# A change to a kernel

A Trainium2 kernel in Tile for eight cores. Each change is traced through the code before it is run; then its result is given, and at the end why.

## The inputs

From the reference program:

~~~python
D_MODEL = 1024
BATCH = 1
SEQ = 2048
DEPTH = 1
HEAD_DIM = 64
N_HEADS_A = 8
N_KV_A = 2
N_HEADS_B = 8
D_A = N_HEADS_A * HEAD_DIM
D_KV_A = N_KV_A * HEAD_DIM
D_B = N_HEADS_B * HEAD_DIM
D_MIX = D_A + D_B
D_IN = D_A + 2 * D_KV_A + 3 * D_B
D_FF = 4 * D_MODEL
D_PLE = 256
GRID_W = 64
ROPE_THETA = 10000.0
ROPE_HALF = HEAD_DIM // 2
Q_BLOCK = 128
DILATED_PATTERNS = ((128, 1), (512, 4), (2048, 16))
N_BUCKETS = 32
MAX_DISTANCE = 1024
EPS = 1e-6
NEG_BIG = -1e30
kernel_name = "hymba_axial_gqa_dilated_swa_encoder_layer"
_drawn_inputs = setup_float32
def setup_float32(seed: int = 0) -> dict:
    key = jax.random.key(0)
    ks = jax.random.split(key, 20)
    nrm = lambda k, shape, scale: jax.random.normal(k, shape, jnp.float32) * scale
    gain = lambda k, shape: 1.0 + 0.05 * jax.random.normal(k, shape, jnp.float32)
    return {
        "x": nrm(ks[0], (BATCH, SEQ, D_MODEL), 1.0),
        "p": nrm(ks[1], (DEPTH, BATCH, SEQ, D_PLE), 1.0),
        "w_in": nrm(ks[2], (DEPTH, D_MODEL, D_IN), D_MODEL ** -0.5),
        "g_attn_pre": gain(ks[3], (DEPTH, D_MODEL)),
        "g_q": gain(ks[4], (DEPTH, HEAD_DIM)),
        "g_k": gain(ks[5], (DEPTH, HEAD_DIM)),
        "g_out_a": gain(ks[6], (DEPTH, D_A)),
        "g_out_b": gain(ks[7], (DEPTH, D_B)),
        "w_out": nrm(ks[8], (DEPTH, D_MIX, D_MODEL), D_MIX ** -0.5),
        "g_attn_post": gain(ks[9], (DEPTH, D_MODEL)),
        "rel_bias": nrm(ks[10], (N_BUCKETS, N_HEADS_B), 0.5),
        "g_mlp_pre": gain(ks[11], (DEPTH, D_MODEL)),
        "w_ff1": nrm(ks[12], (DEPTH, D_MODEL, D_FF), D_MODEL ** -0.5),
        "w_ff2": nrm(ks[13], (DEPTH, D_FF, D_MODEL), D_FF ** -0.5),
        "g_mlp_post": gain(ks[14], (DEPTH, D_MODEL)),
        "g_ple": gain(ks[15], (DEPTH, D_MODEL)),
        "w_ple_gate": nrm(ks[16], (DEPTH, D_MODEL, D_MODEL), D_MODEL ** -0.5),
        "w_ple_proj": nrm(ks[17], (DEPTH, D_PLE, D_MODEL), D_PLE ** -0.5),
    }
def setup_float32(seed=0):
    import zlib
    import numpy as np
    out = dict(_drawn_inputs(seed))
    spreads = {}
    factors = {'g_ple': 23.875}
    for name, (base, spread) in spreads.items():
        noise = np.random.default_rng([zlib.crc32(name.encode()), seed]).standard_normal(out[name].shape)
        drawn = base * np.exp(spread * noise) if base else spread * noise
        out[name] = __import__('jax').numpy.asarray(drawn.astype(out[name].dtype))
    for name, factor in factors.items():
        out[name] = (out[name] * factor).astype(out[name].dtype)
    return out
def setup_inputs():
    return {k: jnp.asarray(v).astype(jnp.bfloat16) for k, v in setup_float32(0).items()}
~~~

## The kernel

This version passes the check below. Parts that the changes do not touch are left out, as marked.

~~~python
import contextlib
import math
import ml_dtypes
import numpy as np
import concourse.bass as bass
from concourse import mybir
BF = mybir.dt.bfloat16
F32 = mybir.dt.float32
ACT = mybir.ActivationFunctionType
ALU = mybir.AluOpType
AX = mybir.AxisListType
GROUPS = [list(range(8))]
EPS = 1e-6
# ... lines 14 to 40 left out
    return sel
def _rope():
    t = np.arange(2048)
    inv = (10000.0 ** (-np.arange(16, dtype=np.float32) / 16)).astype(np.float32)
# ... lines 45 to 51 stand in the diff
    x = ins["x"]
    dve, act, gps, pe, sp = nc.vector, nc.scalar, nc.gpsimd, nc.tensor, nc.sync
    c_ident = nc.inline_tensor(np.eye(128).astype(ml_dtypes.bfloat16), name="c_ident")
    c_sel = nc.inline_tensor(_bias_select().astype(ml_dtypes.bfloat16), name="c_sel")
    c_rope = nc.inline_tensor(_rope(), name="c_rope")
# ... lines 57 to 63 stand in the diff
        small = es.enter_context(tc.tile_pool(name="small", bufs=4))
        ffw = es.enter_context(tc.tile_pool(name="ffw", bufs=1))
        def bank(tag, shape, dtype=F32):
            return ps.tile(shape, dtype, tag=tag, name=tag, bufs=1)
        def unit(shape, dtype=F32):
            return ps.tile(shape, dtype, tag="u", name="u", bufs=2)
# ... lines 70 to 72 left out
        att = es_att.enter_context(tc.tile_pool(name="att", bufs=1, side="right"))
        es_proj = contextlib.ExitStack()
        early = es_proj.enter_context(tc.tile_pool(name="early", bufs=1))
        work = es_proj.enter_context(tc.tile_pool(name="work", bufs=2))
        w_in = ins["w_in"][0].rearrange("(k p) c -> p k c", p=128)
        xo = const.tile([128, 2, 1024], BF, name="xo")
# ... lines 79 to 81 left out
        sp.dma_start(out=w_kv[:], in_=w_in[:, :, 512:768])
        gcol = const.tile([128, 3, 8], BF, name="gcol")
        act.dma_start(out=gcol[:, 2], in_=ins["g_attn_pre"][0].rearrange("(k p) -> p k", p=128))
        ident = const.tile([128, 128], BF, name="ident")
        act.dma_start(out=ident[:], in_=c_ident[:, :])
        pid = sp.partition_id()
        kvh = pid // 4
        gqk = early.tile([128, 2, 64], BF, name="gqk")
# ... lines 90 to 99 stand in the diff
            o = bank("b", [128, 512])
            for _ in range(n):
                pe.matmul(o[:, 0:cols], lhsT=idle[:, 0:128], rhs=idle[:, 0:cols], start=True, stop=True)
        warm(10, 512)
        eps1 = const.tile([128, 2], F32, name="eps1")
        dve.memset(eps1[:, 0:1], EPS)
        dve.memset(eps1[:, 1:2], 64 * EPS)
        mhalf = const.tile([128, 1], F32, name="mhalf")
        dve.memset(mhalf[:], -0.5)
# ... lines 109 to 116 stand in the diff
                eng.tensor_mul(
                    out=t1[:, :, 32 * h : 32 * h + 32], in0=src[:, :, 0:32],
                    in1=g[:, :, 32 * h : 32 * h + 32].to_broadcast([128, n, 32]),
                )
            eng.tensor_mul(
                out=t2[:, :, 0:32], in0=src[:, :, 32:64], in1=gneg[:, which : which + 1, :].to_broadcast([128, n, 32])
            )
            eng.tensor_mul(out=t2[:, :, 32:64], in0=src[:, :, 32:64], in1=g[:, :, 0:32].to_broadcast([128, n, 32]))
        def norm_rope(v, t1, t2, shape, tag):
            sq = work.tile([128, *shape, 64], BF, name="sq" + tag)
            dve.tensor_mul(out=sq[:], in0=v, in1=v)
            s2 = small.tile([128, *shape], F32, name="s2" + tag)
            dve.tensor_reduce(out=s2[:], in_=sq[:], axis=AX.X, op=ALU.add)
            sf = s2[:].rearrange("p a b -> p (a b)") if len(shape) == 2 else s2[:]
            rsqrt(sf, sf, eps1[:, 1:2])
            a = work.tile([128, *shape, 64], BF, name="ra" + tag)
            b = work.tile([128, *shape, 64], BF, name="rb" + tag)
            e = (slice(None),) * (1 + len(shape))
            lo, hi = (*e, slice(0, 32)), (*e, slice(32, 64))
            dve.tensor_mul(out=a[:], in0=v, in1=t1)
            dve.tensor_mul(out=b[lo], in0=v[hi], in1=t2[lo])
# ... lines 138 to 147 stand in the diff
        kv_all = early.tile([128, 8, 520], BF, name="kv_all")
        dve.memset(kv_own[:, 256:520].rearrange("p (h t c) -> p t h c", h=2, t=2)[:, :, :, 64:66], 1.0)
        kv = bank("a", [128, 2, 256])
        cc = es_proj.enter_context(
            tc.collective(
                replica_groups=GROUPS, shared_outs=[*(e[:] for t in xT_all for e in t), kv_all[:]], sems=5
            )
        )
        def gather_x(t, e):
            dst = xT_all[t][e][:].rearrange("p r k c -> p r (k c)")
            sem = cc.sems[2 * t + e]
            inc = cc.remote_dma_broadcast_einops(
                dst, xT_own[t][e][:].rearrange("p k c -> p (k c)"), remote_sem=sem, repeat="R p f -> S p R f"
            )
            cc.wait_inc(sem, inc, acquire=[dst])
        xn, tps = [], []
        for t in T2:
            xn.append(work.tile([128, 1024], BF, name="xn"))
            ss = small.tile([128, 1], F32, name="ss")
# ... lines 167 to 172 stand in the diff
                pe.transpose(tps[t][k // 4][:, k % 4, :], xn[t][:, k * 128 : k * 128 + 128], ident[:])
            dve.tensor_tensor(
                out=xT_own[t][0][:], in0=tps[t][0][:], in1=gpre[:, 0:4].unsqueeze(2).to_broadcast([128, 4, 128]),
# ... lines 176 to 184 left out
        for t in T2:
            for k in range(8):
                pe.matmul(
                    kv[:, t, :], lhsT=xT_own[t][k // 4][:, k % 4, :], rhs=w_kv[:, k, :], start=k == 0, stop=k == 7
# ... lines 189 to 201 stand in the diff
        )
        act.copy(
            out=kv_own[:, 256:520].rearrange("p (h t c) -> p t h c", h=2, t=2)[:, :, :, 0:64],
# ... lines 205 to 211 left out
        for hh in T2:
            pe.transpose(tkk[:, hh, :], kvs[:, hh].rearrange("p t c -> p (t c)"), ident[:])
        dve.tensor_copy(out=kv_own[:, 0:256].rearrange("p (t c) -> p t c", t=2), in_=tkk[:])
        inc = cc.remote_dma_broadcast_einops(kv_all[:], kv_own[:], remote_sem=cc.sems[4], repeat="R p f -> S p R f")
# ... lines 216 to 232 stand in the diff
        for hh in T2:
            mp = bank("cd"[hh], [128, 512])
            pe.matmul(
                mp[:], lhsT=eb[:].to_broadcast([32, 128]), rhs=sel[:, hh * 512 : hh * 512 + 512],
                start=True, stop=True,
            )
# ... lines 239 to 252 stand in the diff
        md = mdram[:]
        sp.dma_start(out=m1[:], in_=bass.AP(md.tensor, md.offset + 127, [[1023, 128], [0, 4], [1, 256]]))
        sp.dma_start(out=m2[:], in_=bass.AP(md.tensor, md.offset + 384 + 127, [[1023, 128], [0, 4], [1, 256]]))
        sp.dma_start(out=m3[:], in_=bass.AP(md.tensor, md.offset + 768 + 127, [[1023, 128], [1, 128]]))
        w_out = w16("w_out")
        wo = ins["w_out"][0]
        sp.dma_start(out=w_out[0:64], in_=wo[0:512, :].rearrange("(h p) d -> p h d", p=64))
        sp.dma_start(out=w_out[64:128], in_=wo[512:1024, :].rearrange("(h p) d -> p h d", p=64))
        f1 = ins["w_ff1"][0].rearrange("(k p) f -> p k f", p=128)
        w_ff1 = []
        def load_ff1(c):
            w_ff1.append(w16("w_ff1"))
            for e in T2:
# ... lines 266 to 340 stand in the diff
        v2 = attb.tile([128, 4, 4, 66], BF, name="v2")
        v3 = attb.tile([128, 16, 66], BF, name="v3")
        vv = vdram[:].rearrange("(j p r) c -> r p j c", p=128, r=4)
        for rr in range(4):
            sp.dma_start(out=v2[:, rr], in_=vv[rr])
        sp.dma_start(out=v3[:], in_=vdram[:].rearrange("(p r) c -> p r c", r=16))
        go = const.tile([128, 8], BF, name="go")
        sp.dma_start(out=go[0:64], in_=ins["g_out_a"][0].rearrange("(h p) -> p h", p=64))
        sp.dma_start(out=go[64:128], in_=ins["g_out_b"][0].rearrange("(h p) -> p h", p=64))
        sp.dma_start(out=gcol[:, 0], in_=ins["g_mlp_pre"][0].rearrange("(k p) -> p k", p=128))
        sp.dma_start(out=gcol[:, 1], in_=ins["g_ple"][0].rearrange("(k p) -> p k", p=128))
# ... lines 352 to 362 stand in the diff
                b = t0 // 512
                m = min(n - c0, -(-((b + 1) * 512 - t0) // step))
                o = t0 - 512 * b
                pe.matmul(
                    ob[b][:, o : o + (m - 1) * step + 1 : step], lhsT=v, rhs=pt[:, c0 : c0 + m],
                    start=not started[b], stop=False, skip_group_check=True,
# ... lines 369 to 418 stand in the diff
                pe.transpose(tb[:, i // 2, i % 2, 0:65], obs[:, c0 : c0 + 128], ident[0:65, 0:65])
            rd = small.tile([128, 4, 2], F32, name="rd")
            dve.reciprocal(out=rd[:], in_=tb[:, :, :, 64])
# ... lines 422 to 426 left out
        late = es.enter_context(tc.tile_pool(name="late", bufs=1, reuse_waits="tile"))
        work = es.enter_context(tc.tile_pool(name="work2", bufs=2, reuse_waits="tile"))
        def mean_sq(src, n, dst, on_dve=False):
            junk = work.tile([128, 1024], BF, name="junk", bufs=1)
            j = junk[:, 0 : int(np.prod(src.shape[1:]))]
            if len(src.shape) == 3:
                j = j.rearrange("p (a b) -> p a b", a=src.shape[1])
            if on_dve:
                dve.scalar_tensor_tensor(j, src, 1 / n, src, ALU.mult, ALU.mult, accum_out=dst)
            else:
                act.activation(out=j, in_=src, func=ACT.Square, scale=n**-0.5, accum_out=dst)
        def transposed(src, tag):
            tp = bank(tag, [128, 8, 128], BF)
            for k in range(8):
                pe.transpose(tp[:, k, :], src[:, 128 * k : 128 * k + 128], ident[:])
            return tp
        def times_rows(dst, src, g):
            dve.tensor_tensor(out=dst, in0=src, in1=g.unsqueeze(2).to_broadcast([128, 8, 128]), op=ALU.mult)
        def mm512(o, lhsT, w, n, c):
            for k in range(n):
# ... lines 447 to 460 stand in the diff
            else:
                dve.scalar_tensor_tensor(v[:, 0:1], v[:, 0:1], bias, v[:, 1:2], ALU.add, ALU.add)
# ... lines 463 to 469 stand in the diff
        x3 = [late.tile([128, 8, 128], BF, name=f"x3{t}") for t in T2]
        fT = [late.tile([128, 32, 128], BF, name=f"fT{t}") for t in T2]
# ... lines 472 to 502 stand in the diff
                    for k in range(8):
                        pe.matmul(
                            pf[:, e, :], lhsT=w_ff1[f // 8][:, k, c0 : c0 + 128], rhs=x2[t][:, k, :],
# ... lines 506 to 516 stand in the diff
            for t in T2:
                for k in T2:
                    pe.transpose(tpp[:, t, k, :], po[:, t, 128 * k : 128 * k + 128], ident[:])
            dve.tensor_copy(out=poT[:], in_=tpp[:])
            for t in T2:
                for c in T2:
# ... lines 523 to 550 stand in the diff
        sp.dma_start(out=arrived[:], in_=yr[1][0:1, 0, 0:2])
        late2 = es.enter_context(tc.tile_pool(name="late2", bufs=1, side="right", reuse_waits="tile"))
        f2 = ins["w_ff2"][0].rearrange("(k p) d -> p k d", p=128)
        w_ff2 = []
        for c in range(4):
            w_ff2.append(late2.tile([128, 8, 1024], BF, name=f"w_ff2{c}") if c < 2 else w16("w_ff2"))
            for e in T2:
                sp.dma_start(
                    out=w_ff2[c][:, 4 * e : 4 * e + 4, :], in_=f2[:, 8 * c + 4 * e : 8 * c + 4 * e + 4, :]
# ... lines 560 to 594 stand in the diff
                sem = cc.sems[c if t == 0 else 2 + c]
                inc = cc.remote_dma_broadcast_einops(
                    every[t][:, :, cs], fin[t][:, cs], remote_sem=sem, repeat="R p f -> S p R f"
                )
                cc.wait_inc(sem, inc, acquire=[every[t][:, :, cs]])
# ... lines 600 to 610 stand in the diff
~~~

## The check

Each version is built for the chip and then run in the instruction-level simulator with its race detector on. The run must end, and the outputs must be finite and agree with the reference within bounds. A version can fail by a data race, a semaphore race, a deadlock, NaN or inf, wrong values, a read of memory that it has not written, or a refusal by the build. The simulator fills memory that was never written with NaN and refuses most reads of bytes that still belong to an earlier tile. Tile gives a tile its slot at its first write; tiles of one tag take their slots in the order in which the code first writes them, while other ready work may be reordered; a deadlock over slots is found when the kernel is built. The race detector takes semaphore waits and drains, with what follows from them, as order. Queue order serves between TensorE's matmuls and transposes, except in the row-tile case below; on another engine it does not order a compute instruction's write after an earlier compute instruction's read, whatever the distance. It also counts as data races, when nothing orders them, two engines on one PSUM bank and 32-partition quadrant, reads included; two matmuls from different row tiles of one tiling mode into one bank and quadrant; and two Pool instructions in which different Q7 cores both read or both write the same 16 partitions, the cores being counted from each operand's start partition. A wait on an engine's compute instruction covers its earlier compute instructions. Most reads of SBUF or PSUM bytes last written under another tensor's name are refused, padding included.

## Change 1, to the kernel above

~~~diff
--- before.py
+++ after.py
@@ -45,7 +45,9 @@
     ang = np.concatenate(
         [(t // 64)[:, None] * inv, (t % 64)[:, None] * inv], axis=-1
     ).astype(np.float32)
-    return (8 * np.concatenate([np.cos(ang), np.sin(ang)], -1)).astype(ml_dtypes.bfloat16)
+    tab = 8 * np.concatenate([np.cos(ang), np.sin(ang)], -1)
+    tab = tab.reshape(16, 128, 64).transpose(1, 0, 2).reshape(128, 1024)
+    return np.ascontiguousarray(tab).astype(ml_dtypes.bfloat16)
 def kernel(tc, ins, outs):
     nc = tc.nc
     out = outs[0]
@@ -57,7 +59,7 @@
     act.preload_act_table_set("natural_log_exp_and_others")
     T2 = range(2)
     with contextlib.ExitStack() as es:
-        es.enter_context(tc.manual_schedule(engines={mybir.EngineType.SP}))
+        es.enter_context(tc.manual_schedule())
         const = es.enter_context(tc.tile_pool(name="const", bufs=1))
         ps = es.enter_context(tc.psum_pool(name="ps", bufs=1))
         dram = es.enter_context(tc.tile_pool(name="dram", bufs=1, space=bass.MemoryType.DRAM))
@@ -90,10 +92,13 @@
         act.dma_start(out=gqk[:, 0], in_=ins["g_q"][0].partition_broadcast(128))
         act.dma_start(out=gqk[:, 1], in_=ins["g_k"][0].partition_broadcast(128))
         rown = early.tile([128, 2, 64], BF, name="rown")
-        sp.dma_start(out=rown[:], in_=c_rope[bass.ds(pid * 256, 256), :].rearrange("(t p) c -> p t c", p=128))
+        sp.dma_start(out=rown[:].rearrange("p t c -> p (t c)"), in_=c_rope[:, bass.ds(pid * 128, 128)])
         w_sb = early.tile([128, 8, 256], BF, name="w_sb")
-        for j, col in enumerate([pid * 64, pid * 64 + 1792, pid * 64 + 768, pid * 64 + 1280]):
-            sp.dma_start(out=w_sb[:, :, j * 64 : j * 64 + 64], in_=w_in[:, :, bass.ds(col, 64)])
+        cols = [pid * 64, pid * 64 + 1792, pid * 64 + 768, pid * 64 + 1280]
+        for j in T2:
+            sp.dma_start(out=w_sb[:, :, j * 64 : j * 64 + 64], in_=w_in[:, :, bass.ds(cols[j], 64)])
+        rope = early.tile([128, 16, 64], BF, name="rope")
+        sp.dma_start(out=rope[:].rearrange("p t c -> p (t c)"), in_=c_rope[:, :])
         idle = early.tile([128, 512], BF, name="idle")
         dve.memset(idle[:], 0.0)
         def warm(n, cols):
@@ -109,8 +114,16 @@
         def rsqrt(dst, src, bias):
             act.activation(out=dst, in_=src, func=ACT.Ln, bias=bias)
             act.activation(out=dst, in_=dst, func=ACT.Exp, scale=-0.5)
-        gneg = early.tile([128, 2, 32], BF, name="gneg")
-        dve.tensor_scalar_mul(gneg[:], gqk[:, :, 32:64], -1.0)
+        ka = att.tile([128, 2048], BF, name="ka")
+        kbz = att.tile([128, 2048], BF, name="kbz")
+        qkb = att.tile([128, 2048], BF, name="qkb")
+        va = att.tile([128, 16, 66], BF, name="va")
+        vb = att.tile([128, 16, 66], BF, name="vb")
+        gps.memset(ka[64:128, :], 0.0)
+        dve.memset(kbz[64:128, :], 0.0)
+        dve.memset(vb[:, :, 64:66], 1.0)
+        gpre = const.tile([128, 8], F32, name="gpre")
+        dve.tensor_copy(out=gpre[:], in_=gcol[:, 2])
         def rope_tables(eng, t1, t2, src, which, n):
             g = gqk[:, which : which + 1, :]
             for h in T2:
@@ -138,10 +151,6 @@
             dve.tensor_mul(out=b[hi], in0=v[lo], in1=t2[hi])
             dve.tensor_add(out=a[:], in0=a[:], in1=b[:])
             dve.tensor_mul(out=v, in0=a[:], in1=s2[:].unsqueeze(len(shape) + 1).to_broadcast([128, *shape, 64]))
-        gpre = const.tile([128, 8], F32, name="gpre")
-        dve.tensor_copy(out=gpre[:], in_=gcol[:, 2])
-        tk = early.tile([128, 2, 2, 64], BF, name="tk")
-        rope_tables(dve, tk[:, 0], tk[:, 1], rown[:], 1, 2)
         xT_own = [[early.tile([128, 4, 128], BF, name=f"xT_own{t}{e}") for e in T2] for t in T2]
         xT_all = [[early.tile([128, 8, 4, 128], BF, name=f"xT_all{t}{e}") for e in T2] for t in T2]
         kv_own = early.tile([128, 520], BF, name="kv_own")
@@ -167,6 +176,12 @@
             act.activation(out=xn[t][:], in_=xo[:, t, :], func=ACT.Square, scale=1 / 32, accum_out=ss[:])
             rsqrt(ss[:], ss[:], eps1[:, 0:1])
             dve.tensor_scalar_mul(xn[t][:], xo[:, t, :], ss[:])
+        gneg = early.tile([128, 2, 32], BF, name="gneg")
+        dve.tensor_scalar_mul(gneg[:], gqk[:, :, 32:64], -1.0)
+        tk = early.tile([128, 2, 2, 64], BF, name="tk")
+        rope_tables(dve, tk[:, 0], tk[:, 1], rown[:], 1, 2)
+        t1q = early.tile([128, 16, 64], BF, name="t1q")
+        t2q = early.tile([128, 16, 64], BF, name="t2q")
         for t in T2:
             tps.append([unit([128, 4, 128], BF) if t else bank("cd"[e], [128, 4, 128], BF) for e in T2])
             for k in range(8):
@@ -189,13 +204,14 @@
                 )
         passed = dram.tile([1, 2], BF, name="passed")
         sp.dma_start(out=passed[:], in_=xT_own[1][1][0:1, 0, 0:2])
-        rope = early.tile([128, 16, 64], BF, name="rope")
-        sp.dma_start(out=rope[:], in_=c_rope[:, :].rearrange("(t p) c -> p t c", p=128))
+        for j in (2, 3):
+            sp.dma_start(out=w_sb[:, :, j * 64 : j * 64 + 64], in_=w_in[:, :, bass.ds(cols[j], 64)])
         rb = early.tile([32, 1], BF, name="rb")
         sp.dma_start(out=rb[:], in_=ins["rel_bias"][:, bass.ds(pid, 1)])
         sel = early.tile([32, 1024], BF, name="sel")
         sp.dma_start(out=sel[:], in_=c_sel[:, :])
         warm(8, 512)
+        rope_tables(dve, t1q[:], t2q[:], rope[:], 0, 16)
         kvs = work.tile([128, 2, 2, 64], BF, name="kvs", bufs=1)
         dve.tensor_copy(
             out=kvs[:].rearrange("p h t c -> p t h c"), in_=kv[:, :, 0:128].rearrange("p t (h c) -> p t h c", h=2)
@@ -216,17 +232,110 @@
         cc.wait_inc(cc.sems[4], inc, acquire=[kv_all[:]])
         gather_x(1, 0)
         gather_x(1, 1)
-        t1q = early.tile([128, 16, 64], BF, name="t1q")
-        t2q = early.tile([128, 16, 64], BF, name="t2q")
-        rope_tables(gps, t1q[:], t2q[:], rope[:], 0, 16)
-        ka = att.tile([128, 2048], BF, name="ka")
-        dve.memset(ka[64:128, :], 0.0)
-        kbz = att.tile([128, 2048], BF, name="kbz")
-        qkb = att.tile([128, 2048], BF, name="qkb")
-        va = att.tile([128, 16, 66], BF, name="va")
-        vb = att.tile([128, 16, 66], BF, name="vb")
-        dve.memset(kbz[64:128, :], 0.0)
-        dve.memset(vb[:, :, 64:66], 1.0)
+        for t in T2:
+            sp.dma_start(
+                out=ka[0:64, :].rearrange("p (r t c) -> t p r c", r=8, t=2)[t],
+                in_=kv_all[64 * t : 64 * t + 64, :, bass.ds(kvh * 128, 128)],
+            )
+        sp.dma_start(
+            out=va[:].rearrange("p (r t) c -> p r (t c)", t=2), in_=kv_all[:, :, bass.ds(kvh * 132 + 256, 132)]
+        )
+        ys = [const.tile([128, 8, 128], BF, name=f"ys{t}") for t in T2]
+        yr = [const.tile([128, 8, 128], BF, name=f"yr{t}") for t in T2]
+        vdram = dram.tile([2048, 66], BF, name="vdram")
+        vdv = vdram[:].rearrange("(r t p) c -> t p r c", t=2, p=128)
+        def project(g, tags):
+            t, r0 = g // 2, 4 * (g % 2)
+            xt = xT_all[t]
+            tiles = slice(2 * r0 + t, 2 * r0 + t + 7, 2)
+            st = {}
+            def natural(k):
+                if k == 0:
+                    st["pq"] = bank(tags[0], [128, 4, 128])
+                for j in range(4):
+                    pe.matmul(
+                        st["pq"][:, j, :], lhsT=xt[k // 4][:, r0 + j, k % 4, :], rhs=w_sb[:, k, 0:128],
+                        start=k == 0 and j == 0, stop=False, skip_group_check=True,
+                    )
+                if k == 7:
+                    qd = st["qd"] = work.tile([128, 4, 128], BF, name="qd")
+                    dve.tensor_copy(out=qd[:, :, 0:64], in_=st["pq"][:, :, 0:64])
+                    act.copy(out=qd[:, :, 64:128], in_=st["pq"][:, :, 64:128])
+                    gps.tensor_copy(out=vb[:, tiles, 0:64], in_=qd[:, :, 64:128])
+                    sp.dma_start(out=vdv[t][:, r0 : r0 + 4, :], in_=vb[:, tiles, :])
+                    norm_rope(qd[:, :, 0:64], t1q[:, tiles], t2q[:, tiles], [4], "q")
+            def transposed_proj(k):
+                if k == 0:
+                    st["pb"] = bank("a", [128, 4, 128])
+                pe.matmul(
+                    st["pb"][:].rearrange("p r c -> p (r c)"), lhsT=w_sb[:, k, 128:256],
+                    rhs=xt[k // 4][:, r0 : r0 + 4, k % 4, :], start=k == 0, stop=k == 7,
+                )
+                if k == 7:
+                    cols = qkb[:].rearrange("p (r t c) -> t p r c", r=8, t=2)[t][:, r0 : r0 + 4, :]
+                    dve.tensor_copy(out=cols, in_=st["pb"][:])
+                    sp.dma_start(
+                        out=kbz[0:64, :].rearrange("p (r t c) -> t p r c", r=8, t=2)[t][:, r0 : r0 + 4, :],
+                        in_=cols[64:128],
+                    )
+            def queries():
+                tq = bank(tags[1], [128, 4, 128], BF)
+                for j in range(4):
+                    pe.transpose(tq[:, j, :], st["qd"][:, j, :], ident[:])
+                qas[g] = att.tile([128, 4, 128], BF, name="qa", bufs=4)
+                dve.tensor_copy(out=qas[g][:], in_=tq[:])
+            return (
+                [lambda k=k: natural(k) for k in range(8)], [lambda k=k: transposed_proj(k) for k in range(8)], [queries]
+            )
+        LAG = 2
+        pipe = []
+        def step(scores, weights, *fill):
+            scores()
+            pipe.append(weights)
+            if len(pipe) > LAG:
+                pipe.pop(0)()
+            for f in fill:
+                f()
+        def drain(*fill):
+            pipe.pop(0)()
+            for f in fill:
+                f()
+        def mixer_a(g):
+            t, r0 = g // 2, 4 * (g % 2)
+            st = {}
+            def scores(kp):
+                s = unit([128, 2, 512])
+                for e in T2:
+                    j = 2 * kp + e
+                    pe.matmul(
+                        s[:, e, :], lhsT=ka[:, 128 * j : 128 * j + 128],
+                        rhs=qas[g][:].rearrange("p a c -> p (a c)"), start=True, stop=True,
+                    )
+                st[kp] = att.tile([128, 2, 512], BF, name="pt", bufs=3)
+                act.activation(out=st[kp][:], in_=s[:], func=ACT.Exp, scale=0.125)
+            def weights(kp):
+                if kp == 0:
+                    st["o"] = bank("cd"[g % 2], [128, 4, 66])
+                oa = st["o"]
+                for e in T2:
+                    j = 2 * kp + e
+                    for i in range(4):
+                        pe.matmul(
+                            oa[:, i, 0:65], lhsT=st[kp][:, e, 128 * i : 128 * i + 128], rhs=va[:, j, 0:65],
+                            start=j == 0 and i == 0, stop=False, skip_group_check=True,
+                        )
+                if kp == 7:
+                    rd = small.tile([128, 4], F32, name="rda")
+                    dve.reciprocal(out=rd[:], in_=oa[:, :, 64])
+                    dve.tensor_mul(
+                        out=ys[t][:, r0 : r0 + 4, 0:64], in0=oa[:, :, 0:64],
+                        in1=rd[:].unsqueeze(2).to_broadcast([128, 4, 64]),
+                    )
+            return [((lambda k=k: scores(k)), (lambda k=k: weights(k))) for k in range(8)]
+        qas = [None] * 4
+        p0, p1, p2, p3 = project(0, "bc"), project(1, "dc"), project(2, "bd"), project(3, "bb")
+        for f in p0[0] + p0[1] + p1[0] + p0[2] + p1[1] + p1[2]:
+            f()
         eb = early.tile([32, 1], BF, name="eb")
         act.activation(out=eb[:], in_=rb[:], func=ACT.Exp)
         mrow = early.tile([128, 1024], BF, name="mrow")
@@ -239,14 +348,6 @@
             dve.tensor_copy(out=mrow[:, hh * 512 : hh * 512 + 512], in_=mp[:])
         mdram = dram.tile([128, 1024], BF, name="mdram")
         sp.dma_start(out=mdram[:], in_=mrow[:])
-        for t in T2:
-            sp.dma_start(
-                out=ka[0:64, :].rearrange("p (r t c) -> t p r c", r=8, t=2)[t],
-                in_=kv_all[64 * t : 64 * t + 64, :, bass.ds(kvh * 128, 128)],
-            )
-        sp.dma_start(
-            out=va[:].rearrange("p (r t) c -> p r (t c)", t=2), in_=kv_all[:, :, bass.ds(kvh * 132 + 256, 132)]
-        )
         m1 = att.tile([128, 4, 256], BF, name="m1")
         m2 = att.tile([128, 4, 256], BF, name="m2")
         m3 = att.tile([128, 128], BF, name="m3")
@@ -266,75 +367,11 @@
                 sp.dma_start(
                     out=w_ff1[c][:, 4 * e : 4 * e + 4, :], in_=f1[:, 4 * e : 4 * e + 4, c * 1024 : c * 1024 + 1024]
                 )
-        ys = [const.tile([128, 8, 128], BF, name=f"ys{t}") for t in T2]
-        yr = [const.tile([128, 8, 128], BF, name=f"yr{t}") for t in T2]
-        vdram = dram.tile([2048, 66], BF, name="vdram")
-        vdv = vdram[:].rearrange("(r t p) c -> t p r c", t=2, p=128)
-        def project(g):
-            t, r0 = g // 2, 4 * (g % 2)
-            xt = xT_all[t]
-            tiles = slice(2 * r0 + t, 2 * r0 + t + 7, 2)
-            pq = bank("bd"[g % 2], [128, 4, 128])
-            for k in range(8):
-                for j in range(4):
-                    pe.matmul(
-                        pq[:, j, :], lhsT=xt[k // 4][:, r0 + j, k % 4, :], rhs=w_sb[:, k, 0:128],
-                        start=k == 0 and j == 0, stop=False, skip_group_check=True,
-                    )
-            qd = work.tile([128, 4, 128], BF, name="qd")
-            dve.tensor_copy(out=qd[:, :, 0:64], in_=pq[:, :, 0:64])
-            act.copy(out=qd[:, :, 64:128], in_=pq[:, :, 64:128])
-            gps.tensor_copy(out=vb[:, tiles, 0:64], in_=qd[:, :, 64:128])
-            norm_rope(qd[:, :, 0:64], t1q[:, tiles], t2q[:, tiles], [4], "q")
-            pb = bank("a", [128, 4, 128])
-            for k in range(8):
-                pe.matmul(
-                    pb[:].rearrange("p r c -> p (r c)"), lhsT=w_sb[:, k, 128:256], rhs=xt[k // 4][:, r0 : r0 + 4, k % 4, :],
-                    start=k == 0, stop=k == 7,
-                )
-            tq = bank("bd"[g % 2], [128, 4, 128], BF)
-            for j in range(4):
-                pe.transpose(tq[:, j, :], qd[:, j, :], ident[:])
-            qa = att.tile([128, 4, 128], BF, name="qa", bufs=4)
-            dve.tensor_copy(out=qa[:], in_=tq[:])
-            sp.dma_start(out=vdv[t][:, r0 : r0 + 4, :], in_=vb[:, tiles, :])
-            cols = qkb[:].rearrange("p (r t c) -> t p r c", r=8, t=2)[t][:, r0 : r0 + 4, :]
-            dve.tensor_copy(out=cols, in_=pb[:])
-            sp.dma_start(
-                out=kbz[0:64, :].rearrange("p (r t c) -> t p r c", r=8, t=2)[t][:, r0 : r0 + 4, :],
-                in_=cols[64:128],
-            )
-            return qa
-        def mixer_a(g, qa):
-            t, r0 = g // 2, 4 * (g % 2)
-            oa = bank("cd"[g % 2], [128, 4, 66])
-            for kp in range(8):
-                s = unit([128, 2, 512])
-                for e in T2:
-                    j = 2 * kp + e
-                    pe.matmul(
-                        s[:, e, :], lhsT=ka[:, 128 * j : 128 * j + 128],
-                        rhs=qa[:].rearrange("p a c -> p (a c)"), start=True, stop=True,
-                    )
-                pt = att.tile([128, 2, 512], BF, name="pt", bufs=3)
-                act.activation(out=pt[:], in_=s[:], func=ACT.Exp, scale=0.125)
-                for e in T2:
-                    j = 2 * kp + e
-                    for i in range(4):
-                        pe.matmul(
-                            oa[:, i, 0:65], lhsT=pt[:, e, 128 * i : 128 * i + 128], rhs=va[:, j, 0:65],
-                            start=j == 0 and i == 0, stop=False, skip_group_check=True,
-                        )
-            rd = small.tile([128, 4], F32, name="rda")
-            dve.reciprocal(out=rd[:], in_=oa[:, :, 64])
-            dve.tensor_mul(
-                out=ys[t][:, r0 : r0 + 4, 0:64], in0=oa[:, :, 0:64],
-                in1=rd[:].unsqueeze(2).to_broadcast([128, 4, 64]),
-            )
-        qas = [project(0), project(1)]
-        mixer_a(0, qas[0])
         load_ff1(0)
-        qas += [project(2), project(3)]
+        fill = p2[0] + p2[1] + p2[2] + p3[0] + p3[1] + p3[2]
+        a0, a1 = mixer_a(0), mixer_a(1)
+        for n, u in enumerate(a0 + a1[:4]):
+            step(*u, *fill[3 * n : 3 * n + 3])
         es_proj.close()
         es_b = contextlib.ExitStack()
         attb = es_b.enter_context(tc.tile_pool(name="attb", bufs=1, side="right"))
@@ -352,11 +389,15 @@
         grow = const.tile([128, 2, 1024], BF, name="grow")
         sp.dma_start(out=grow[:, 0], in_=ins["g_attn_post"][0].partition_broadcast(128))
         sp.dma_start(out=grow[:, 1], in_=ins["g_mlp_post"][0].partition_broadcast(128))
-        for c in range(1, 4):
+        for c in (1, 2):
             load_ff1(c)
-        ob = [bank(t, [65, 512]) for t in "abcd"]
+        for u in a1[4:]:
+            step(*u)
+        ob = []
         started = [False] * 4
         def pv(v, pt, lo, n, step):
+            if not ob:
+                ob.extend(bank(t, [65, 512]) for t in "abcd")
             c0 = 0
             while c0 < n:
                 t0 = lo + c0 * step
@@ -369,50 +410,67 @@
                 )
                 started[b] = True
                 c0 += m
-        def band(k_of, q_of, v_of, n_of, m, step):
-            s = unit([128, 4, 256])
-            pt = att.tile([128, 4, 256], BF, name="pt", bufs=3)
+        def band(k_of, q_of, v_of, n_of, m, step_):
             lim = [n_of(j) for j in range(4)]
-            for j, (a0, a1) in enumerate(lim):
-                q0 = q_of(j) + step * a0
-                pe.matmul(
-                    s[:, j, a0:a1], lhsT=kbz[:, k_of(j) : k_of(j) + 127 * step + 1 : step],
-                    rhs=qkb[:, q0 : q0 + step * (a1 - a0 - 1) + 1 : step], start=True, stop=True,
-                )
-            f = slice(lim[0][0], 768 + lim[3][1])
-            sf, pf, mf = (z[:].rearrange("p a b -> p (a b)") for z in (s, pt, m))
-            act.activation(out=pf[:, f], in_=sf[:, f], func=ACT.Exp, scale=0.125)
-            dve.tensor_mul(out=pf[:, f], in0=pf[:, f], in1=mf[:, f])
-            for j, (a0, a1) in enumerate(lim):
-                pv(v_of(j), pt[:, j, a0:a1], q_of(j) + step * a0, a1 - a0, step)
-        for u in range(4):
+            st = {}
+            def scores():
+                s = unit([128, 4, 256])
+                pt = st["pt"] = att.tile([128, 4, 256], BF, name="pt", bufs=3)
+                for j, (a0, a1) in enumerate(lim):
+                    q0 = q_of(j) + step_ * a0
+                    pe.matmul(
+                        s[:, j, a0:a1], lhsT=kbz[:, k_of(j) : k_of(j) + 127 * step_ + 1 : step_],
+                        rhs=qkb[:, q0 : q0 + step_ * (a1 - a0 - 1) + 1 : step_], start=True, stop=True,
+                    )
+                f = slice(lim[0][0], 768 + lim[3][1])
+                sf, pf, mf = (z[:].rearrange("p a b -> p (a b)") for z in (s, pt, m))
+                act.activation(out=pf[:, f], in_=sf[:, f], func=ACT.Exp, scale=0.125)
+                dve.tensor_mul(out=pf[:, f], in0=pf[:, f], in1=mf[:, f])
+            def weights():
+                for j, (a0, a1) in enumerate(lim):
+                    pv(v_of(j), st["pt"][:, j, a0:a1], q_of(j) + step_ * a0, a1 - a0, step_)
+            return scores, weights
+        def comb(u):
+            st = {}
+            def scores():
+                s = unit([128, 8, 128])
+                pt = st["pt"] = att.tile([128, 8, 128], BF, name="pt", bufs=3)
+                for jj in range(8):
+                    rr = 8 * u + jj
+                    pe.matmul(
+                        s[:, jj, :], lhsT=kbz[:, rr : rr + 2033 : 16], rhs=qkb[:, rr : rr + 2033 : 16],
+                        start=True, stop=True,
+                    )
+                act.activation(out=pt[:], in_=s[:], func=ACT.Exp, scale=0.125)
+                dve.tensor_mul(out=pt[:], in0=pt[:], in1=m3[:].unsqueeze(1).to_broadcast([128, 8, 128]))
+            def weights():
+                for jj in range(8):
+                    rr = 8 * u + jj
+                    pv(v3[:, rr, 0:65], st["pt"][:, jj, :], rr, 128, 16)
+            return scores, weights
+        units_b = [
             band(
-                lambda j: 512 * u + 128 * j, lambda j: 512 * u + 128 * j - 64, lambda j: vb[:, 4 * u + j, 0:65],
-                lambda j: (64 if 4 * u + j == 0 else 0, 192 if 4 * u + j == 15 else 256), m1, 1,
-            )
-        for rr in range(4):
+                lambda j, u=u: 512 * u + 128 * j, lambda j, u=u: 512 * u + 128 * j - 64,
+                lambda j, u=u: vb[:, 4 * u + j, 0:65],
+                lambda j, u=u: (64 if 4 * u + j == 0 else 0, 192 if 4 * u + j == 15 else 256), m1, 1,
+            )
+            for u in range(4)
+        ]
+        units_b += [
             band(
-                lambda j: rr + 512 * j, lambda j: rr + 512 * j - 256, lambda j: v2[:, rr, j, 0:65],
+                lambda j, r=r: r + 512 * j, lambda j, r=r: r + 512 * j - 256, lambda j, r=r: v2[:, r, j, 0:65],
                 lambda j: (64 if j == 0 else 0, 192 if j == 3 else 256), m2, 4,
             )
-        for u in T2:
-            s = unit([128, 8, 128])
-            pt = att.tile([128, 8, 128], BF, name="pt", bufs=3)
-            for jj in range(8):
-                rr = 8 * u + jj
-                pe.matmul(
-                    s[:, jj, :], lhsT=kbz[:, rr : rr + 2033 : 16], rhs=qkb[:, rr : rr + 2033 : 16],
-                    start=True, stop=True,
-                )
-            act.activation(out=pt[:], in_=s[:], func=ACT.Exp, scale=0.125)
-            dve.tensor_mul(out=pt[:], in0=pt[:], in1=m3[:].unsqueeze(1).to_broadcast([128, 8, 128]))
-            for jj in range(8):
-                rr = 8 * u + jj
-                pv(v3[:, rr, 0:65], pt[:, jj, :], rr, 128, 16)
+            for r in range(4)
+        ]
+        units_b += [comb(u) for u in T2]
+        for u in units_b:
+            step(*u)
         obs = attb.tile([65, 2048], BF, name="obs")
-        for b in range(4):
-            dve.tensor_copy(out=obs[:, 512 * b : 512 * b + 512], in_=ob[b][:])
-        for hh in T2:
+        def finish_b1():
+            for b in (2, 0, 1, 3):
+                dve.tensor_copy(out=obs[:, 512 * b : 512 * b + 512], in_=ob[b][:])
+        def finish_b2(hh):
             tb = bank("ab"[hh], [128, 4, 2, 66], BF)
             for i in range(8):
                 c0 = 1024 * hh + 128 * i
@@ -447,14 +505,16 @@
                 pe.matmul(
                     o[:], lhsT=lhsT(k), rhs=w(k)[:, 512 * c : 512 * c + 512], start=k == 0, stop=k == n - 1
                 )
-        def residual(o, g, bias, res, dst):
-            v = small.tile([128, 2], F32, name="v")
-            og = work.tile([128, 1024], F32, name="og")
-            for c in T2:
-                mean_sq(o[c][:], 1024, v[:, c : c + 1])
-                dve.tensor_mul(
-                    out=og[:, 512 * c : 512 * c + 512], in0=o[c][:], in1=grow[:, g, 512 * c : 512 * c + 512]
-                )
+        def residual_stats(st, o, c, g):
+            if c == 0:
+                st["v"] = small.tile([128, 2], F32, name="v")
+                st["og"] = work.tile([128, 1024], F32, name="og")
+            mean_sq(o[:], 1024, st["v"][:, c : c + 1])
+            dve.tensor_mul(
+                out=st["og"][:, 512 * c : 512 * c + 512], in0=o[:], in1=grow[:, g, 512 * c : 512 * c + 512]
+            )
+        def residual_sum(st, g, bias, res, dst):
+            v = st["v"]
             if g == 0:
                 dve.tensor_add(out=v[:, 0:1], in0=v[:, 0:1], in1=v[:, 1:2])
                 rsqrt(v[:, 0:1], v[:, 0:1], bias)
@@ -463,7 +523,7 @@
                 gps.tensor_tensor(out=v[:, 0:1], in0=v[:, 0:1], in1=mhalf[:], op=ALU.pow)
             for c in T2:
                 cs = slice(512 * c, 512 * c + 512)
-                dve.scalar_tensor_tensor(dst[:, cs], og[:, cs], v[:, 0:1], res[:, cs], ALU.mult, ALU.add)
+                dve.scalar_tensor_tensor(dst[:, cs], st["og"][:, cs], v[:, 0:1], res[:, cs], ALU.mult, ALU.add)
         h1 = [late.tile([128, 1024], BF, name=f"h1{t}") for t in T2]
         h2 = [late.tile([128, 1024], BF, name=f"h2{t}") for t in T2]
         x2 = [late.tile([128, 8, 128], BF, name=f"x2{t}") for t in T2]
@@ -472,31 +532,37 @@
         e1 = [late.tile([128, 1], F32, name=f"e1{t}") for t in T2]
         ppj = late.tile([128, 2, 1024], BF, name="ppj")
         def post_attention(t, tags):
-            v = small.tile([128, 2], F32, name="vy")
-            for a in T2:
-                mean_sq(yr[t][:, :, 64 * a : 64 * a + 64], 512, v[:, a : a + 1], t == 0)
-            rsqrt(v[:], v[:], eps1[:, 0:1])
-            yn = work.tile([128, 8, 128], BF, name="yn")
-            for a in T2:
-                dve.tensor_scalar_mul(
-                    yn[:, :, 64 * a : 64 * a + 64], yr[t][:, :, 64 * a : 64 * a + 64], v[:, a : a + 1]
-                )
-            tp = transposed(yn[:].rearrange("p a b -> p (a b)"), tags[0])
-            yT = work.tile([128, 8, 128], BF, name="yT")
-            times_rows(yT[:], tp[:], go[:])
-            o = []
-            for c in T2:
-                o.append(bank(tags[1 - c], [128, 512]))
-                mm512(o[c], lambda k: yT[:, k, :], lambda k: w_out[:, k, :], 8, c)
-            residual(o, 0, eps1[:, 0:1], xo[:, t, :], h1[t])
-            tp = transposed(h1[t], tags[0])
-            times_rows(x2[t][:], tp[:], gcol[:, 0, :])
-            mean_sq(h1[t][:], 1024, e1[t][:], True)
-            dve.tensor_scalar_add(e1[t][:], e1[t][:], EPS)
-            dve.tensor_mul(out=e1[t][:], in0=e1[t][:], in1=e1[t][:])
-            dve.tensor_scalar_mul(e1[t][:], e1[t][:], EPS)
+            st = {}
+            def norms():
+                v = small.tile([128, 2], F32, name="vy")
+                for a in T2:
+                    mean_sq(yr[t][:, :, 64 * a : 64 * a + 64], 512, v[:, a : a + 1], t == 0)
+                rsqrt(v[:], v[:], eps1[:, 0:1])
+                st["yn"] = work.tile([128, 8, 128], BF, name="yn")
+                for a in T2:
+                    dve.tensor_scalar_mul(
+                        st["yn"][:, :, 64 * a : 64 * a + 64], yr[t][:, :, 64 * a : 64 * a + 64], v[:, a : a + 1]
+                    )
+            def turn():
+                tp = transposed(st["yn"][:].rearrange("p a b -> p (a b)"), tags[0])
+                st["yT"] = work.tile([128, 8, 128], BF, name="yT")
+                times_rows(st["yT"][:], tp[:], go[:])
+            def out_proj(c):
+                st[c] = bank(tags[1 - c], [128, 512])
+                mm512(st[c], lambda k: st["yT"][:, k, :], lambda k: w_out[:, k, :], 8, c)
+                residual_stats(st, st[c], c, 0)
+            def add():
+                residual_sum(st, 0, eps1[:, 0:1], xo[:, t, :], h1[t])
+            def turn2():
+                tp = transposed(h1[t], tags[0])
+                times_rows(x2[t][:], tp[:], gcol[:, 0, :])
+                mean_sq(h1[t][:], 1024, e1[t][:], True)
+                dve.tensor_scalar_add(e1[t][:], e1[t][:], EPS)
+                dve.tensor_mul(out=e1[t][:], in0=e1[t][:], in1=e1[t][:])
+                dve.tensor_scalar_mul(e1[t][:], e1[t][:], EPS)
+            return norms, turn, lambda: out_proj(0), lambda: out_proj(1), add, turn2
         def ff1(t, tags):
-            for f in range(0, 32, 4):
+            def piece(f):
                 pf = bank(tags[(f // 4) % len(tags)], [128, 4, 128])
                 for e in range(4):
                     c0 = 128 * ((f + e) % 8)
@@ -506,11 +572,9 @@
                             start=k == 0, stop=k == 7,
                         )
                 rl = work.tile([128, 4, 128], BF, name="rl")
-                if t == 0:
-                    dve.tensor_scalar_max(rl[:], pf[:], 0.0)
-                else:
-                    act.activation(out=rl[:], in_=pf[:], func=ACT.Relu)
+                act.activation(out=rl[:], in_=pf[:], func=ACT.Relu)
                 dve.tensor_mul(out=fT[t][:, f : f + 4, :], in0=rl[:], in1=rl[:])
+            return [lambda f=f: piece(f) for f in range(0, 32, 4)]
         def p_projection(tags):
             poT = const.tile([128, 2, 2, 128], BF, name="poT")
             tpp = bank(tags[0], [128, 2, 2, 128], BF)
@@ -523,28 +587,39 @@
                     pq = bank(tags[c], [128, 512])
                     mm512(pq, lambda k: poT[:, t, k, :], lambda k: w_ple[:, k, :], 2, c)
                     act.activation(out=ppj[:, t, 512 * c : 512 * c + 512], in_=pq[:], func=ACT.Copy, scale=0.5)
-        def ff2(t, tags):
-            o = []
-            for c in T2:
-                o.append(bank(tags[c], [128, 512]))
-                mm512(o[c], lambda k: fT[t][:, k, :], lambda k: w_ff2[k // 8][:, k % 8, :], 32, c)
-            return o
+        def ff2(o, t, c, ks):
+            for k in ks:
+                pe.matmul(
+                    o[:], lhsT=fT[t][:, k, :], rhs=w_ff2[k // 8][:, k % 8, 512 * c : 512 * c + 512],
+                    start=k == 0, stop=k == 31,
+                )
+        es_cc = contextlib.ExitStack()
+        cc = es_cc.enter_context(tc.collective(replica_groups=GROUPS, shared_outs=[y[:] for y in yr], sems=2))
+        passed2 = dram.tile([1, 2], BF, name="passed2")
         w_ple = late.tile([128, 2, 1024], BF, name="w_ple")
-        sp.dma_start(out=w_ple[:], in_=ins["w_ple_proj"][0].rearrange("(k p) d -> p k d", p=128))
         po = const.tile([128, 2, 256], BF, name="po")
-        sp.dma_start(out=po[:], in_=ins["p"][0, 0].rearrange("(t p) d -> p t d", p=128))
-        with tc.collective(replica_groups=GROUPS, shared_outs=[y[:] for y in yr], sems=2) as cc:
-            def swap(t):
-                inc = cc.remote_dma_broadcast_einops(
-                    yr[t][:], ys[t][:], remote_sem=cc.sems[t], rearrange="R p S f -> S p R f"
-                )
-                cc.wait_inc(cc.sems[t], inc, acquire=[yr[t][:]])
-            mixer_a(1, qas[1])
-            swap(0)
-            post_attention(0, "ab")
-            mixer_a(2, qas[2])
-            mixer_a(3, qas[3])
-            swap(1)
+        def swap(t):
+            inc = cc.remote_dma_broadcast_einops(
+                yr[t][:], ys[t][:], remote_sem=cc.sems[t], rearrange="R p S f -> S p R f"
+            )
+            cc.wait_inc(cc.sems[t], inc, acquire=[yr[t][:]])
+            if t == 0:
+                sp.dma_start(out=passed2[:], in_=yr[0][0:1, 0, 0:2])
+                sp.dma_start(out=w_ple[:], in_=ins["w_ple_proj"][0].rearrange("(k p) d -> p k d", p=128))
+                sp.dma_start(out=po[:], in_=ins["p"][0, 0].rearrange("(t p) d -> p t d", p=128))
+                load_ff1(3)
+        post0, post1 = post_attention(0, "ab"), post_attention(1, "cd")
+        fills = {
+            1: [finish_b1],
+            4: [lambda: finish_b2(0), lambda: finish_b2(1), lambda: swap(0)],
+            9: [post0[0]], 11: [post0[1]], 13: [post0[2]], 14: [post0[3]], 15: [post0[4]],
+        }
+        for n, u in enumerate(mixer_a(2) + mixer_a(3)):
+            step(*u, *fills.get(n, []))
+        drain()
+        drain()
+        swap(1)
+        es_cc.close()
         es_b.close()
         es_att.close()
         arrived = dram.tile([1, 2], BF, name="arrived")
@@ -560,35 +635,43 @@
                 )
         w_gate = w16("w_gate")
         sp.dma_start(out=w_gate[:], in_=ins["w_ple_gate"][0].rearrange("(k p) d -> p k d", p=128))
-        post_attention(1, "cd")
-        ff1(0, "ab")
         p_projection("cd")
-        ff1(1, "cdab")
+        post0[5]()
+        f10 = ff1(0, "ab")
+        for n in range(8):
+            f10[n]()
+            for k in {1: [0], 2: [1], 3: [2, 3], 4: [4], 6: [5]}.get(n, []):
+                post1[k]()
+        for n, f in enumerate(ff1(1, "cdab")):
+            f()
         every = [w16("every") for _ in T2]
         cc = es.enter_context(
             tc.collective(replica_groups=GROUPS, shared_outs=[e[:] for e in every], sems=6)
         )
+        gple = const.tile([128, 8], F32, name="gple")
+        dve.tensor_copy(out=gple[:], in_=gcol[:, 1])
         fin = h1
-        def tail(t, o, tags, n):
-            residual(o, 1, e1[t][:], h1[t], h2[t])
-            for e in T2:
+        def tail(t, tags, n):
+            st = {}
+            def turn(e):
                 tp = unit([128, 4, 128], BF)
                 for k in range(4):
                     pe.transpose(tp[:, k, :], h2[t][:, 512 * e + 128 * k : 512 * e + 128 * k + 128], ident[:])
                 (act.copy if e and t else dve.tensor_copy)(out=x3[t][:, 4 * e : 4 * e + 4], in_=tp[:])
-            v = small.tile([128, 2], F32, name="v3")
-            for e in T2:
-                mean_sq(h2[t][:, 512 * e : 512 * e + 512], 256, v[:, e : e + 1])
-            dve.scalar_tensor_tensor(v[:, 0:1], v[:, 0:1], 4 * EPS, v[:, 1:2], ALU.add, ALU.add)
-            gps.tensor_tensor(out=v[:, 0:1], in0=v[:, 0:1], in1=mhalf[:], op=ALU.pow)
+            def scale():
+                v = st["v"] = small.tile([128, 2], F32, name="v3")
+                for e in T2:
+                    mean_sq(h2[t][:, 512 * e : 512 * e + 512], 256, v[:, e : e + 1])
+                dve.scalar_tensor_tensor(v[:, 0:1], v[:, 0:1], 4 * EPS, v[:, 1:2], ALU.add, ALU.add)
+                gps.tensor_tensor(out=v[:, 0:1], in0=v[:, 0:1], in1=mhalf[:], op=ALU.pow)
             w = 1024 // n
-            for c in range(n):
+            def gate(c):
                 cs = slice(w * c, w * c + w)
                 o = bank(tags[c % len(tags)], [128, w])
                 for k in range(8):
                     pe.matmul(o[:], lhsT=x3[t][:, k, :], rhs=w_gate[:, k, cs], start=k == 0, stop=k == 7)
                 th = work.tile([128, w], BF, name="th")
-                act.activation(out=th[:], in_=o[:], func=ACT.Tanh, scale=v[:, 0:1])
+                act.activation(out=th[:], in_=o[:], func=ACT.Tanh, scale=st["v"][:, 0:1])
                 gp = work.tile([128, w], F32, name="gp")
                 dve.scalar_tensor_tensor(gp[:], th[:], 1.0, ppj[:, t, cs], ALU.add, ALU.mult)
                 dve.tensor_add(out=fin[t][:, cs], in0=gp[:], in1=h2[t][:, cs])
@@ -600,11 +683,33 @@
                 sp.dma_start(
                     out=out[0].rearrange("(r t p) d -> t p r d", r=8, t=2)[t][:, :, cs], in_=every[t][:, :, cs]
                 )
-        gple = const.tile([128, 8], F32, name="gple")
-        dve.tensor_copy(out=gple[:], in_=gcol[:, 1])
+            return turn, scale, gate
         for k in range(8):
             dve.tensor_scalar_mul(w_gate[:, k, :], w_gate[:, k, :], gple[:, k : k + 1])
-        o0 = ff2(0, "ab")
-        tail(0, o0, "ab", 2)
-        o1 = ff2(1, "cd")
-        tail(1, o1, "abcd", 4)
+        st0, st1 = {}, {}
+        for c in T2:
+            o = bank("ab"[c], [128, 512])
+            ff2(o, 0, c, range(32))
+            residual_stats(st0, o, c, 1)
+        residual_sum(st0, 1, e1[0][:], h1[0], h2[0])
+        turn, scale, gate = tail(0, "ab", 2)
+        o = bank("c", [128, 512])
+        ff2(o, 1, 0, range(0, 14))
+        turn(0)
+        turn(1)
+        scale()
+        ff2(o, 1, 0, range(14, 22))
+        gate(0)
+        ff2(o, 1, 0, range(22, 32))
+        residual_stats(st1, o, 0, 1)
+        gate(1)
+        o = bank("d", [128, 512])
+        ff2(o, 1, 1, range(32))
+        residual_stats(st1, o, 1, 1)
+        residual_sum(st1, 1, e1[1][:], h1[1], h2[1])
+        turn, scale, gate = tail(1, "abcd", 4)
+        turn(0)
+        turn(1)
+        scale()
+        for c in range(4):
+            gate(c)
~~~

### Trace

1. Hunks in order.
- `_rope` returns [128, 1024].
- `manual_schedule()` now covers every engine.
- `rown`, `rope` and `w_sb` loads are recut, with columns j = 2, 3 after `passed`.
- `gneg`, `tk` and `gpre` move. `ka`, `kbz`, `vb` and their memsets come earlier, and `ka[64:128]` goes from `dve` to `gps`.
- The 16-tile `rope_tables` goes from `gps` to `dve`.
- `project` and `mixer_a` become closures run by `step` with `LAG = 2`. Tags touched: banks a to d, `u`, `pt`, `qd`, `qa`.
- Bands and combs join the same pipe, and `ob` is made lazily.
- `residual`, `post_attention`, `ff1`, `ff2` and `tail` are split. `load_ff1(3)`, `w_ple` and `po` load inside `swap(0)`, after `passed2`. The final block interleaves ff2(1) with tail(0).

2. Rope layout. Row p, column 64t+c of the table holds token 128t+p. Core pid owns tiles 2·pid and 2·pid+1, so its columns start at 128·pid, which is `bass.ds(pid * 128, 128)`. For pid = 7 the range is 896 to 1023. `rope` is [128, 16, 64], 1024 columns, an exact match. The values are the same ones relaid.

3. Weights. `cols` gives A queries (pid·64), B values (1792), B queries (768) and B keys (1280). `natural` reads 0:128, loaded early. `transposed_proj` reads 128:256, loaded after `passed` and before its first matmul in program order. The inner `cols` is local to `transposed_proj`, and `warm` takes its own parameter. Nothing reads an unwritten column.

4. Moved tables. Does `rope_tables` meet an unwritten `gneg`? `gneg` is written after the xn loop, before the `tk` call and the `t1q` call. `rope` is queued on SP before `passed`. `tk` precedes its use on `kvs`, and `gpre` precedes its first multiply. Closed by those positions.

5. With every engine in program order, a wait on data always points back. A cycle over a tag's slots needs a tile whose first write precedes, in program order, the last access of the tile whose slot it takes, or is the same instruction as that access. The tags named below are checked for that.

6. `pt`, 3 slots. Step k runs `scores()` with k-1 and k-2 still in `pipe`; weights k-3 ran at step k-1. So `pt` k takes the slot of k-3, whose reads are already issued. At the band joins the same deque is used, and every shape is 1024 elements. `u` has 2 slots, and each `u` tile that `scores` fills is read by the Exp within `scores`. No cycle.

7. Banks in the projections. p0: b, a, tq c. p1: pq d, a, tq c. The list p0[0]+p0[1]+p1[0]+p0[2]+p1[1]+p1[2] reads each bank out before its next tile. The `mp` tiles follow in c and d.
The fill has 34 entries, at 3 per step over 12 steps, 36 places, so all run before `es_proj.close()`. p2 queries is entry 16, step 5, in d; p3 natural opens b at entry 17; p3 queries is entry 33, step 11, in b. mixer 0 takes c at step 2 and mixer 1 takes d at step 10, after p2's tq was copied. `qd` has 2 slots: p2 fills at entry 7 and p3 at entry 24, with p0's and p1's transposes long issued. `qas[1]` is set before step 8. Closed.

8. Pipe into B. After 12 steps, mixer 1 weights 2 and 3 wait. Four more scores leave 6 and 7, popped by band steps 0 and 1. Band step 2 pops band 0's weights, and `pv` makes `ob`. Mixer 1's normalise of d ran at weights 7, and a, b, c are released. `started` still sets the first `start` per bank, and the pv order is unchanged. The lambdas bind `u=u` and `r=r`, and the locals `a0, a1` sit inside nested functions, so the outer `a1[4:]` is intact.

9. Out of B. comb 0 and comb 1 weights pop at n = 0 and 1 of the last loop, and `finish_b1` follows at n = 1. Mixer 2 takes c at n = 2, after `ob[2]` was copied. `finish_b2` uses a and b at n = 4, then `swap(0)`. ys[0] needs mixers 0 and 1 plus both `finish_b2` calls; all precede it (the lines that store the B half are left out). post0 uses a, b, a at n = 11, 13, 14; mixer 3 takes d at n = 10. Two drains precede `swap(1)`, so ys[1] is complete.

10. SP queue. `passed2` reads yr[0] after `wait_inc` with acquire. `load_ff1(3)` is still ahead of the `w_ff2` loads, so the `w16` tag order is unchanged. The size of that tag is left out. If `w_ff2` or `w_gate` waits for an older weight, the readers are post1, ff1(0) and ff1(1), none of which needs a later SP transfer. `po` and `w_ple` come before those too. No cycle seen.

11. Late phase. `p_projection` holds c and d, then is read out. post1 runs turn in c, out_proj in d then c, turn2 in c, beside ff1(0) in a and b. `x2[0]` comes from `post0[5]()` just before, and `x2[1]` at n = 6 before ff1(1). `yn`, `yT`, `og` and `v` have at most two generations live. Closed.

12. Final block. The group in c is split 0..13, 14..21, 22..31, with only transposes in `u` and gate matmuls in a and b between. The Trainium skill's PSUM page makes `first_mm` clear only the bank of its own output, so c keeps its sum. tail(1) gates use a to d after their reads. `fin` is `h1`; gate(0) writes it after `residual_sum` read h1[0]. Semaphore indices reach 2 + 3 = 5 of 6. `gple` is filled before `w_gate` is scaled.

13. GpSimd. `gps.memset(ka[64:128, :], 0.0)` starts at partition 64, so cores counted from there put core 0 on 64 to 79. Later `gps.tensor_copy(out=vb[:, tiles, 0:64], ...)` puts core 4 on 64 to 79. Is there a wait between? The bytes differ, but the stated rule names partitions. The Trainium skill's GPSIMD page says consecutive Pool instructions are no barrier between cores. The copy waits for ACT's `qd`, hence PE, hence the gathered `xT_all`. Whether that chain covers the memset depends on which engine issues the gathers and what the collective drains, and neither is printed. The old code's Pool operations printed here all started at partition 0. This stays a possible fault, not a shown one.

14. The memset's data: PE reads `ka` in mixer 0 under the same tile name. DMA fills rows 0:64 and the memset rows 64:128, so all 128 rows are written. bf16 SBUF is legal for GpSimd. `vb` columns 64:66 come from DVE and 0:64 from Pool before the DMA to `vdram`.

15. Space. `t1q`, `rope`, `att` and `late` tiles are the same sizes in the same pools, so there is no growth that matters.

16. Weighing. Slots, banks and data order close on the printed lines. The riskiest new access for order is `ob[2]` against mixer 2's bank c, closed by `for b in (2, 0, 1, 3)` in `finish_b1` at n = 1. The remaining doubt is the partition-64 Pool memset of step 13, a possible data race. The forecast is a pass.

Verdict before the run: it passes the check (chance of passing: 69 in 100).

### Result

The version passed the check.

## Why change 1 passed

A near version read memory that it had not written, or went out of bounds:

~~~text
concourse.bass_interp.WorkerFailure: Worker process crashed during simulation: 1 (exit code 1), 2 (exit code 1), 3 (exit code 1), 4 (exit code 1), 5 (exit code 1), 6 (exit code 1), 7 (exit code 1), 8 (exit code 1)
Worker 1 raised RuntimeError: Attempt to read data for sbuf tensor kbz_160 (id: 18) accessed memory that's partially uninitialized
(The other workers' errors are in this exception's `raised`, and on stderr.)
~~~

From that version to this one:

~~~diff
--- before.py
+++ after.py
@@ -120,5 +120,6 @@
         va = att.tile([128, 16, 66], BF, name="va")
         vb = att.tile([128, 16, 66], BF, name="vb")
-        dve.memset(ka[64:128, :], 0.0)
+        gps.memset(ka[64:128, :], 0.0)
+        dve.memset(kbz[64:128, :], 0.0)
         dve.memset(vb[:, :, 64:66], 1.0)
         gpre = const.tile([128, 8], F32, name="gpre")
~~~

The rule is the check's own: most reads of memory that was never written are refused, a matmul operand's included. The place that could most easily break is `kbz`. In `project`, `sp.dma_start` fills only `kbz[0:64, :]`, from `cols[64:128]` of `qkb`. Yet `band` and `comb` pass `kbz[:, ...]` as `lhsT`, so TensorE contracts over all 128 partitions. Rows 64:128 therefore have one writer, `dve.memset(kbz[64:128, :], 0.0)`. It is written right after the tile is made and long before the first band, and Tile's dependency on the tile makes the matmul wait for it.

The zeros also carry the arithmetic. Rows 64:128 of `qkb` hold the B keys, and the zero rows keep them out of the scores.

The change deletes the old memset beside the old `kbz` tile and restates it earlier. The near version lacks the restated line, and its message names `kbz_160` as "partially uninitialized": half was filled by DMA and half never written. The other differing line moves the `ka` memset from `dve` to `gps`. Both versions write those `ka` rows, so that line does not bear on the message.

On a chip. No chip run of this version is shown, and a pass in the simulator leaves that open.

The trace in hindsight. The trace reached the pass without closing the place where the near version failed. Step 1 lists `kbz` among the moved memsets, but step 14 counts all 128 rows only for `ka`; no step counts the rows of `kbz` or says that its memset is the only writer of rows 64:128.

Step 12 is false in "gate matmuls in a and b between": inside the split group only `gate(0)`, in a, intervenes. `gate(1)`, in b, comes after `range(22, 32)`. Its conclusion about bank c stands.

Step 13's Pool doubt is settled for the checker by the pass. The check's rule goes by partitions, so the different bytes would not have excused the pair: on that rule the pass means that the detector found the memset and the copies ordered. Which wait gives that order is not printed. Steps 5 and 10 rest partly on unprinted builder behaviour and pool sizes; the pass shows no slot deadlock was found.

To carry over. When a change moves tile setup, list every tile whose matmul operand takes all 128 partitions while a DMA fills only some, and find the surviving line that writes the rest of each.
